# A change to a kernel

A Trainium2 kernel in raw Bass. Each change is traced through the code before it is run; then its result is given, and at the end why.

## The inputs

From the reference program:

~~~python
D_MODEL = 1024
BATCH = 1
SEQ = 256
DEPTH = 2
HEAD_DIM = 64
N_HEADS = D_MODEL // HEAD_DIM
H_DSA = N_HEADS // 2
H_FOX = N_HEADS - H_DSA
D_LATENT = D_MODEL // 8
H_IDX = 8
D_IDX = 64
TOPK_MAX = 256
Q_BLOCK = 128
D_FF = ((8 * D_MODEL // 3 + 127) // 128) * 128
N_BUCKETS = 32
MAX_DISTANCE = 128
EPS = 1e-6
NEG = -1e30
kernel_name = 'hybrid_dsa_fox_macaron'
_drawn_inputs = setup_inputs
def setup_inputs(seed: int = 0) -> dict:
    key = jax.random.key(seed)
    ks = jax.random.split(key, 20)
    in_width = H_DSA * HEAD_DIM + D_LATENT + H_IDX * D_IDX + D_IDX + H_IDX + 3 * H_FOX * HEAD_DIM + H_FOX
    f32 = jnp.float32
    def nrm(k, shape, fan_in):
        return jax.random.normal(k, shape, f32) * (fan_in ** -0.5)
    def gain(k, shape):
        return 1.0 + 0.05 * jax.random.normal(k, shape, f32)
    return {
        'x': jax.random.normal(ks[0], (BATCH, SEQ, D_MODEL), f32),
        'ffn1_norm': gain(ks[1], (DEPTH, D_MODEL)),
        'ffn1_gate': nrm(ks[2], (DEPTH, D_MODEL, D_FF), D_MODEL),
        'ffn1_up': nrm(ks[3], (DEPTH, D_MODEL, D_FF), D_MODEL),
        'ffn1_down': nrm(ks[4], (DEPTH, D_FF, D_MODEL), D_FF),
        'mix_norm': gain(ks[5], (DEPTH, D_MODEL)),
        'w_in': nrm(ks[6], (DEPTH, D_MODEL, in_width), D_MODEL),
        'b_forget': 2.0 + 3.0 * jax.random.uniform(ks[7], (DEPTH, H_FOX), f32),
        'ckv_norm': gain(ks[8], (DEPTH, D_LATENT)),
        'w_uk': nrm(ks[9], (DEPTH, D_LATENT, H_DSA, HEAD_DIM), D_LATENT),
        'w_uv': nrm(ks[10], (DEPTH, D_LATENT, H_DSA, HEAD_DIM), D_LATENT),
        'w_out': nrm(ks[11], (DEPTH, D_MODEL, D_MODEL), D_MODEL),
        'ffn2_norm': gain(ks[12], (DEPTH, D_MODEL)),
        'ffn2_gate': nrm(ks[13], (DEPTH, D_MODEL, D_FF), D_MODEL),
        'ffn2_up': nrm(ks[14], (DEPTH, D_MODEL, D_FF), D_MODEL),
        'ffn2_down': nrm(ks[15], (DEPTH, D_FF, D_MODEL), D_FF),
        'rel_bias': 0.5 * jax.random.normal(ks[16], (N_BUCKETS, H_DSA), f32),
        'final_norm': gain(ks[17], (D_MODEL,)),
    }
def setup_inputs(seed=0):
    import zlib
    import numpy as np
    out = dict(_drawn_inputs(seed))
    spreads = {}
    factors = {}
    for name, (base, spread) in spreads.items():
        noise = np.random.default_rng([zlib.crc32(name.encode()), seed]).standard_normal(out[name].shape)
        drawn = base * np.exp(spread * noise) if base else spread * noise
        out[name] = __import__('jax').numpy.asarray(drawn.astype(out[name].dtype))
    for name, factor in factors.items():
        out[name] = (out[name] * factor).astype(out[name].dtype)
    return out
~~~

## The kernel

This version passes the check below. Parts that the changes do not touch are left out, as marked.

~~~python
from contextlib import ExitStack
import numpy as np
import concourse.bass as bass
from concourse import mybir
F32 = mybir.dt.float32
F32R = mybir.dt.float32r
BF16 = mybir.dt.bfloat16
ALU = mybir.AluOpType
ACT = mybir.ActivationFunctionType
P = 128
D = 1024
S = 256
S3 = 3 * P
DEPTH = 2
NB = S // P
KT = D // P
HD = 64
NH = 8
TOPK = S // 4
DFF = ((8 * D // 3 + P - 1) // P) * P
NF = DFF // P
NBUCKET = 32
MAXDIST = 128
EPS = 1e-6
# ... lines 25 to 29 left out
UNIT = 1024
FRONT = 2 * UNIT
CHUNK = 3 * UNIT
MIXC = 12
LC = 2 * NF + MIXC
NCHUNK = DEPTH * LC
TAB = 384
TINY = 8
KW = HD + 2 * NH
MIX_USED = [(KT * (P + KW), TINY), (FRONT, UNIT), (FRONT, UNIT), (FRONT, UNIT), (FRONT, UNIT), (FRONT, UNIT),
            (FRONT, TINY), (FRONT, UNIT), (UNIT, TINY), (FRONT, UNIT), (FRONT, UNIT), (UNIT, UNIT)]
NEXT = [(MIX_USED[0], MIX_USED[1][0]), ((FRONT, UNIT), FRONT)] * (DEPTH - 1) + [(MIX_USED[0], MIX_USED[1][0]), ((0, 0), 0)]
KI, QI, KA, QA, FX = 0, 1, 5, 9, 13
NFEAT = 21
# ... lines 44 to 50 left out
C_CM = C_GN + DEPTH * NG
# ... lines 52 to 55 left out
def trunk(nc, x, stream, final_gain, consts, rel_bias, out, table):
    with ExitStack() as ctx:
        def sb(name, shape, dt=F32):
            return ctx.enter_context(nc.sbuf_tensor(name, shape, dt))
# ... lines 60 to 64 left out
        X = sb("X", [P, NB, D])
# ... lines 66 to 74 left out
        ms = sb("ms", [P, NB])
        rstd = sb("rstd", [P, NB])
        mhalf = sb("mhalf", [P, NB])
        fgain = sb("fgain", [P, D])
# ... lines 79 to 81 left out
        hhi = sb("hhi", [P, 2, S], F32R)
        hlo = sb("hlo", [P, 2, S], F32R)
# ... lines 84 to 87 left out
        feat = sb("feat", [P, NFEAT, S])
        xn = feat[:, NFEAT - 9:NFEAT - 1, :].rearrange("p a t -> p (a t)").rearrange("p (b d) -> p b d", b=NB)
        val = sb("val", [P, NB, D])
        gsum, usum, glo, ulo = (val[:, i // 2, i % 2 * 512:i % 2 * 512 + 512].rearrange("p (a t) -> p a t", a=2)
                                for i in range(4))
# ... lines 93 to 100 stand in the diff
        mz = sb("mz", [P, NB, NH])
        ez = sb("ez", [P, NB, NH])
        lz = sb("lz", [P, NB, NH])
        logf = sb("logf", [P, NB, NH])
        logf_hi = sb("logf_hi", [P, NB, NH], F32R)
# ... lines 106 to 129 left out
        gains_all = cst[:, C_GN:C_CM].rearrange("p (l g) -> p l g", l=DEPTH)
# ... lines 131 to 135 left out
        onehot_r = ohi[0:NBUCKET, 0:2, :].rearrange("p a t -> p (a t)")[:, 0:TAB]
        rbhi, rblo = (olo[0:NBUCKET, 0, i * NH:(i + 1) * NH] for i in range(2))
        tab = prT[0:NH, 0, :]
        ps = ctx.enter_context(nc.psum_tensor("ps", [P, 8, 512], F32))
        GU = 4
        ROWS_FFN, ROWS_MIX = 2, 7
# ... lines 142 to 150 stand in the diff
        tlo = [t[:, i, :] for t in (ur, ht) for i in range(2)]
        tsum = [val[:, i // 2, D // 2 + i % 2 * S:D // 2 + (i % 2 + 1) * S] for i in range(4)]
        front_in, back_in = sems("front_in0 front_in1"), sems("back_in0 back_in1")
        lead_in, x_in = sems("lead_in0 lead_in1 lead_in2"), sems("x_in0 x_in1")
        lead_hi, id_in = sems("lead_hi id_in")
        table_in, const_in, rb_in, fgain_in = sems("table_in const_in rb_in fgain_in")
        table_out, bias_in, out_done = sems("table_out bias_in out_done")
        half_set, nident_set, rb_set, tab_mm, tab_sb = sems(
            "half_set nident_set rb_set tab_mm tab_sb")
        hi_front, hi_back = sems("hi_front hi_back")
        w_front, w_back = sems("w_front w_back")
        front_done, back_done = sems("front_done back_done")
        x_ready, ss_out, ms_out, rstd_out, diag_out, rows_mm, rows_out = sems(
            "x_ready ss_out ms_out rstd_out diag_out rows_mm rows_out")
# ... lines 165 to 167 left out
        sig_out, hg_out, h_out, hhi_out, hlo_out, acc_mm = sems("sig_out hg_out h_out hhi_out hlo_out acc_mm")
        feat_mm, feat_out, ka_out, qi_out, wo_mm = sems("feat_mm feat_out ka_out qi_out wo_mm")
        tlo_out, tsum_out, scaled_out = sems("tlo_out tsum_out scaled_out")
        part_out, xg_out, fin_act = sems("part_out")[0], sems("xg_out0 xg_out1"), sems("fin_act")[0]
# ... lines 172 to 184 left out
        (fin_out,) = sems("fin_out")
# ... lines 186 to 193 left out
        def _(sp):
            sp.dma_start(X[:, 0, :], x[:, 0, :]).then_inc(x_in[0], 16)
            sp.dma_start(X[:, 1, :], x[:, 1, :]).then_inc(x_in[1], 16)
            for g, at in ((0, slice(0, 512)), (1, slice(512, UNIT)), (2, slice(UNIT, FRONT))):
                sp.dma_start(raw[:, 0, at], stream[0, :, at]).then_inc(lead_in[g], 16)
            def load_front(s, i):
                sp.dma_start(raw[:, s, 0:FRONT], stream[bass.ds(i * 2 + s, 1), :, 0:FRONT].rearrange(
                    "a p n -> (a p) n")).then_inc(front_in[s], 16)
            def load_back(s, i):
                sp.dma_start(raw[:, s, FRONT:CHUNK], stream[bass.ds(i * 2 + s, 1), :, FRONT:CHUNK].rearrange(
                    "a p n -> (a p) n")).then_inc(back_in[s], 16)
            def reload(i):
                for s in range(2):
                    sp.wait_ge(w_front, (i * 2 + s - 1) * 2)
                    load_front(s, i)
                    sp.wait_ge(w_back, i * 2 + s - 1)
                    load_back(s, i)
            load_front(1, 0)
            load_back(0, 0)
            load_back(1, 0)
            sp.dma_start(cst[:, C_CM:C_U], consts[:, C_CM:C_U]).then_inc(const_in, 16)
            sp.dma_start(tri_raw, consts[:, C_U:NC]).then_inc(tri_in, 16)
# ... lines 216 to 227 stand in the diff
            nc.gpsimd.memset(mhalf[:], -0.5).then_inc(half_set, 1)
            pool.wait_ge(half_set, 1)
            def power(n):
                for b in range(NB):
                    pool.wait_ge(ms_out, n * NB + b + 1)
                    nc.gpsimd.tensor_tensor(rstd[:, b:b + 1], ms[:, b:b + 1], mhalf[:, b:b + 1],
                                            ALU.pow).then_inc(rstd_out, 1)
            def split_front(l, m, half):
                k = NF + m
                s, at = k % 2, slice(half * UNIT, (half + 1) * UNIT)
# ... lines 238 to 241 left out
            def split_back(l, k):
                s, at = k % 2, slice(FRONT, CHUNK)
                if chunk(l, k):
                    pool.wait_ge(w_back, chunk(l, k))
                pool.wait_ge(hi_back, chunk(l, k) + 1)
                nc.gpsimd.tensor_tensor(wlo[:, s, at], raw[:, s, at], whi[:, s, at].bitcast(F32),
                                        ALU.subtract).then_inc(w_back, 1)
            def scale(l, t0, t1):
                for t in range(t0, t1):
                    pool.wait_ge(tsum_out, l * NWIDE + (t + 1))
                    nc.gpsimd.tensor_tensor(feat[:, QA + t, :], tsum[t % 4], rows[:, :], ALU.mult).then_inc(scaled_out, 1)
            def share(l, hh):
# ... lines 254 to 257 left out
                for b, at, m in ((0, slice(0, P), P), (1, slice(P, S3), S)):
                    t = nc.gpsimd.tensor_tensor(pr[:, s, at], pr[:, s, at], rinv[:, b, hh:hh + 1].to_broadcast([P, m]),
                                                ALU.mult)
# ... lines 261 to 263 left out
            nc.gpsimd.tensor_copy(rbhi, rb).then_inc(rb_set, 1)
            nc.gpsimd.tensor_copy(onehot_r, onehot).then_inc(rb_set, 1)
            pool.wait_ge(rb_set, 2)
            nc.gpsimd.tensor_tensor(rblo, rb, rbhi.bitcast(F32), ALU.subtract).then_inc(rb_set, 1)
            up = slice(UNIT, FRONT)
            pool.wait_ge(lead_in[2], 16)
            nc.gpsimd.tensor_copy(whi[:, 0, up], raw[:, 0, up]).then_inc(hi_front, 2)
            pool.wait_ge(hi_front, 2)
            pool.wait_ge(w_front, 1)
            nc.gpsimd.tensor_tensor(wlo[:, 0, up], raw[:, 0, up], whi[:, 0, up].bitcast(F32), ALU.subtract
# ... lines 274 to 282 stand in the diff
                power(l * 3 + 1)
                pool.wait_ge(cms_out, l + 1)
                nc.gpsimd.tensor_tensor(crstd[:, :], cms[:, :], mhalf[:, :], ALU.pow).then_inc(crstd_out, 1)
                split_front(l, 4, 0)
# ... lines 287 to 289 left out
                split_back(l, NF + 4)
# ... lines 291 to 295 left out
                for hh in range(2 * NH):
# ... lines 297 to 300 left out
                    if hh in (1, 3):
                        nc.gpsimd.tensor_tensor(decay[:, :, (hh - 1) * P:hh * P], decay[:, :, hh // 2 * P + P:hh // 2 * P + S],
                                                cmask[:, P:S].unsqueeze(1).to_broadcast([P, NH, P]), ALU.add
# ... lines 304 to 306 left out
            pool.wait_ge(x_ready, LAST * 2 * NB + 2)
            nc.gpsimd.tensor_tensor(xg[0], X[:, 0, 512:D], fgain[:, 512:D], ALU.mult).then_inc(xg_out[0], 1)
            power(LAST)
        @block.scalar
        def _(act):
            def split_front(l, k, i=0, used=FRONT):
                act.wait_ge(front_in[k % 2], front_arrivals(l, k, i))
                for at in (slice(0, used // 2), slice(used // 2, used)):
                    nc.scalar.copy(whi[:, k % 2, at], raw[:, k % 2, at]).then_inc(hi_front, 1)
            def split_back(l, k, i=0, used=UNIT):
                act.wait_ge(back_in[k % 2], arrivals(l, k, i))
                nc.scalar.copy(whi[:, k % 2, FRONT:FRONT + used],
                               raw[:, k % 2, FRONT:FRONT + used]).then_inc(hi_back, 1)
            def squares(n, b):
                act.wait_ge(x_ready, n * (2 * NB) + (2 * b + 2))
                nc.scalar.activation(xn[:, b, :], X[:, b, :], ACT.Square,
                                     accum_out=ss[:, b:b + 1]).then_inc(ss_out, 1)
            def norm(n, g, l, first=False):
# ... lines 325 to 327 left out
                for k in range(KT):
                    if k % 2 == 0:
                        act.wait_ge(xt_mm, n * (KT // 2) + (k // 2 + 1))
                    nc.scalar.mul(xhi[:, k, :], ps[:, 4 + k // 2, S * (k % 2):S * (k % 2) + S],
# ... lines 332 to 336 left out
            def ffn(l, phase):
                k0 = phase * (NF + MIXC)
                def step(f, i=0, back=UNIT, front=FRONT):
                    s, n = f % 2, l * (2 * NF) + i * 2 + (phase * NF + f)
                    bank = GU + 2 * s
                    if f > 0:
                        act.wait_ge(gate_mm, n + 1)
                        nc.scalar.copy(glo[:, s, :], ps[:, bank, S:2 * S]).then_inc(glo_out, 1)
                    act.wait_ge(hg_out, n + 1)
                    nc.scalar.activation(sig[:, s, :], hg[:, s, :], ACT.Sigmoid).then_inc(sig_out, 1)
                    if 0 < f < NF - 1:
                        act.wait_ge(front_done, n + 1)
                        nc.scalar.copy(ulo[:, s, :], ps[:, bank + 1, S:2 * S]).then_inc(ulo_out, 1)
                    act.wait_ge(h_out, n + 1)
                    nc.scalar.copy(hhi[:, s, :], hf[:, s, :]).then_inc(hhi_out, 1)
                    if back:
                        if f > 0:
                            act.wait_ge(back_done, n)
                        split_back(l, k0 + f + 1, i, back)
                    if front:
                        act.wait_ge(front_done, n + 1)
                        split_front(l, k0 + f + 2, i, front)
                if (l, phase) == (0, 0):
                    act.wait_ge(tab_mm, 1)
                    nc.scalar.mul(tab, ps[0:NH, TABB, 0:TAB], 1.0 / SCALE).then_inc(tab_sb, 1)
                    act.wait_ge(tab_sb, 1)
                    act.dma_start(table[:, 0:TAB], tab).then_inc(table_out, 16)
# ... lines 364 to 368 left out
                if (l, phase) == (0, 0):
                    act.wait_ge(table_out, 16)
                    act.dma_start(table[:, TAB:P * TAB].rearrange("h (p y) -> h p y", y=TAB),
                                  table[:, 0:TAB].unsqueeze(1).to_broadcast([NH, P - 1, TAB])).then_inc(table_out, 16)
                (front, back), after = NEXT[l * 2 + phase]
                step(NF - 2, front=front)
                step(NF - 1, back=back, front=after)
            def mix(l):
                def front(m):
                    split_front(l, NF + m, used=MIX_USED[m][0] if m < MIXC else FRONT)
                def back(m):
                    split_back(l, NF + m, used=MIX_USED[m][1] if m < MIXC else UNIT)
                def probs(hh):
# ... lines 382 to 385 left out
                    nc.scalar.activation(pr[:, t, 0:P], lg[:, t, 0:P], ACT.Exp, bias=nm[:, t, 0:1],
                                         scale=-1.0, accum_out=rsum[:, 0, hh:hh + 1])
                    nc.scalar.activation(pr[:, t, P:S3], lg[:, t, P:S3], ACT.Exp, bias=nm[:, t, 1:2],
                                         scale=-1.0, accum_out=rsum[:, 1, hh:hh + 1]).then_inc(pr_out, 1)
# ... lines 390 to 395 left out
                if l == 0:
                    act.wait_ge(table_out, 32)
                    skew = table[:, P - 1:P - 1 + P * (TAB - 1)].rearrange("h (p y) -> p h y", y=TAB - 1)
                    act.dma_start(bias[:, :, :], skew[:, :, 0:S]).then_inc(bias_in, 16)
                    act.dma_start(fgain[:, :], final_gain).then_inc(fgain_in, 16)
                back(1)
                act.wait_ge(ct_out, l + 1)
                nc.scalar.activation(csq, ct, ACT.Square).then_inc(csq_out, 1)
# ... lines 404 to 414 left out
                nc.scalar.mul(ncum, ps[0:NH, SUM, 0:S], -1.0 / SCALE).then_inc(ncum_out, 1)
# ... lines 416 to 419 left out
                nc.scalar.mul(chi[:, :], cn, gains_all[:, l, G_CKV:G_CKV + 1]).then_inc(chi_out, 1)
# ... lines 421 to 449 left out
                for b in range(NB):
                    nc.scalar.copy(val[:, b, 0:D // 2], ps[:, b, :]).then_inc(va_out, 1)
# ... lines 452 to 466 left out
                for p in range(NPAIR + 2):
# ... lines 468 to 484 left out
                    if p == 4:
                        act.wait_ge(vf_mm, l * 2 * 4 + 2 * 4)
                        for b in range(NB):
                            nc.scalar.mul(val[:, b, D // 2:D], ps[:, VALB + b, :], rstd[:, b:b + 1]).then_inc(vf_out, 1)
# ... lines 489 to 506 left out
            act.dma_start(onehot, consts[0:NBUCKET, C_OH:C_OH + TAB]).then_inc(table_in, 16)
# ... lines 508 to 510 left out
            for l in range(DEPTH):
                norm(l * 3, G_FFN1, l, first=l == 0)
                if l == 0:
                    split_back(l, 0)
                ffn(l, 0)
                norm(l * 3 + 1, G_MIX, l)
                mix(l)
# ... lines 518 to 534 stand in the diff
                nc.tensor.matmul(out_, a[0], b[0], start=start, stop=False)
                nc.tensor.matmul(out_, a[0], b[1], start=False, stop=False)
                return nc.tensor.matmul(out_, a[1], b[0], start=False, stop=stop)
            def wide(bank, a, k):
                nc.tensor.matmul(ps[:, bank, :], a[0], xboth[:, k, :], start=k == 0, stop=False)
                return nc.tensor.matmul(ps[:, bank, 0:S], a[1], xhi[:, k, :], start=False, stop=k == KT - 1)
            def first(pairs, n):
                for k in range(KT):
                    pe.wait_ge(xhi_out, n + k + 1)
                    for out_, a in pairs:
                        nc.tensor.matmul(out_, a(k)[0], xhi[:, k, :], start=k == 0, stop=False)
                        nc.tensor.matmul(out_, a(k)[1], xhi[:, k, :], start=False, stop=False)
                for k in range(KT):
                    pe.wait_ge(xlo_out, n + k + 1)
# ... lines 549 to 554 stand in the diff
            def lead(n):
                def lead_w(part, g, k):
                    return part[:, 0, g * UNIT + k * P:g * UNIT + (k + 1) * P]
                def gate_low(k):
                    nc.tensor.matmul(ps[:, 0, 0:S], lead_w(wlo, 0, k), xhi[:, k, :], start=False, stop=False)
                for k in range(KT):
                    if k % 4 == 0:
# ... lines 562 to 568 stand in the diff
                        gate_low(2 * k - KT)
                        gate_low(2 * k - KT + 1)
                gate_low(KT - 2)
                gate_low(KT - 1)
                pe.wait_ge(hi_front, 2)
                for k in range(KT):
                    nc.tensor.matmul(ps[:, 1, 0:S], lead_w(whi, 1, k), xhi[:, k, :], start=k == 0, stop=False)
                for k in range(KT):
                    pe.wait_ge(xlo_out, n + k + 1)
                    if k == KT - 2:
                        pe.wait_ge(w_front, 2)
                        for m in range(KT):
                            nc.tensor.matmul(ps[:, 1, 0:S], lead_w(wlo, 1, m), xhi[:, m, :], start=False, stop=False)
# ... lines 582 to 591 stand in the diff
                at = slice(0, S) if b is None else slice(b * P, (b + 1) * P)
                return xhi[:, k, at], xlo[:, k, at]
            def front_here(l, k, i=0, half=1):
                pe.wait_ge(w_front, chunk(l, k, i) * 2 + (half + 1))
            def back_here(l, k, i=0):
                pe.wait_ge(w_back, chunk(l, k, i) + 1)
            def norm(n):
                for b in range(NB):
                    for k in range(KT):
                        if k % 4 == 0:
                            pe.wait_ge(x_ready, n * (2 * NB) + (2 * b + k // 4 + 1))
                        t = nc.tensor.transpose(ps[:, 4 + k // 2, S * (k % 2) + b * P:S * (k % 2) + (b + 1) * P],
                                                X[:, b, k * P:(k + 1) * P], ident)
# ... lines 605 to 608 left out
            def spread(bank):
                for part in (diag_hi, diag_lo):
                    t = nc.tensor.matmul(ps[:, bank, 0:S], ones[:, :], part[:, :, :].rearrange("p b t -> p (b t)"),
                                         start=part is diag_hi, stop=part is diag_lo)
                return t
            def spread_rows(n, bank):
                pe.wait_ge(diag_out, n + 1)
                spread(bank).then_inc(rows_mm, 1)
            def ffn(l, phase):
                k0 = phase * (NF + MIXC)
                def up(f, i=0):
                    s, n = f % 2, l * (2 * NF) + i * 2 + (phase * NF + f)
                    if f == 0:
                        if (l, phase) == (0, 0):
# ... lines 623 to 629 stand in the diff
                                         l * (3 * KT) + 2 * phase * KT)
                        gate.then_inc(gate_mm, 1)
                        up.then_inc(front_done, 1)
                        return
                    for g in range(2):
                        if f >= 3:
                            if g == 0:
                                pe.wait_ge(gsum_out, l * (2 * NF - 2) + i * 2 + (phase * (NF - 1) + f - 2))
                            else:
                                pe.wait_ge(usum_out, l * (2 * NF - 4) + i * 2 + (phase * (NF - 2) + f - 2))
                        front_here(l, k0 + f, i, g)
                        for k in range(KT):
                            if f == 1 and g == 0 and k == KT // 2:
                                spread_rows(l * 3 + 2 * phase, ROWS_FFN)
                            if f == NF - 1 and g == 1:
                                t = three(ps[:, GU + 2 * s + 1, 0:S], w(s, UNIT + k * P, P), xt(k), k == 0, k == KT - 1)
# ... lines 646 to 648 left out
                def down(f, i=0):
                    s, n = f % 2, l * (2 * NF) + i * 2 + (phase * NF + f)
                    back_here(l, k0 + f, i)
                    pe.wait_ge(hlo_out, n + 1)
                    for b in range(NB):
                        h = (hhi[:, s, b * P:(b + 1) * P], hlo[:, s, b * P:(b + 1) * P])
                        for j in range(2):
                            t = three(ps[:, 2 * b + j, :], h, w(s, FRONT + j * 512, 512), f == 0, f == NF - 1)
# ... lines 657 to 662 stand in the diff
                    pe.wait_ge(tab_sb, 1)
                down(0)
                with pe.Fori(0, NF // 2 - 2) as i:
                    up(2, i)
                    down(1, i)
                    up(3, i)
                    down(2, i)
# ... lines 670 to 677 stand in the diff
                    return m % 2
                def back(m):
                    back_here(l, NF + m)
                    return m % 2
                def tile(j, s, at, midway=None, bank=GU):
                    if QI + 2 <= j < QA:
                        pe.wait_ge(qi_out, l * NQI + (j - 2))
                    elif j >= QA + NWIDE + 2:
                        pe.wait_ge(feat_out, l * NTILE + (j - QA - NWIDE))
                    elif j >= QA + NWIDE:
                        pe.wait_ge(tsum_out, l * NWIDE + (j - QA - 1))
                    for k in range(KT):
                        if midway and k == KT // 2:
                            midway()
                        t = three(ps[:, bank + j % 2, 0:S], w(s, at + k * P, P), xt(k), k == 0, k == KT - 1)
                    t.then_inc(feat_mm, 1)
                def wide_tile(t, s, at):
                    if t < 2:
                        pe.wait_ge(ka_out, l * (QA - KA) + (t + 3))
                    elif t < 4:
# ... lines 698 to 703 left out
                def value(u, b, s, at):
                    for kk in range(2):
                        t = three(ps[:, VALB + b, :], xt(2 * u + kk, b), w(s, at + kk * 512, 512),
                                  2 * u + kk == 0, 2 * u + kk == KT - 1)
                    t.then_inc(vf_mm, 1)
                def project(k, b, s, at):
                    a = ohi[:, k, b * P:(b + 1) * P], olo[:, k, b * P:(b + 1) * P]
                    for j in range(2):
                        t = three(ps[:, 2 * b + j, :], a, w(s, at + j * 512, 512), k == 0, k == KT - 1)
                        if k == KT - 1 and j == 0:
                            t.then_inc(acc_mm, 1)
                    t.then_inc(wo_mm, 1)
                def logits(p):
# ... lines 717 to 722 left out
                    elif g:
# ... lines 724 to 727 left out
                    for i in range(2):
                        rows = slice(HD * i, HD * i + HD)
                        nc.tensor.matmul(ps[:, LOGB + i, 0:P], feat[rows, q, 0:P], feat[rows, key, 0:P],
                                         start=g == 1, stop=True, skip_group_check=True)
                    for i in range(2):
                        rows = slice(HD * i, HD * i + HD)
                        nc.tensor.matmul(ps[:, LOGB + i, P:S3], feat[rows, q, P:S], feat[rows, key, :],
                                         start=g == 1, stop=True, skip_group_check=True).then_inc(qk_mm, 1)
# ... lines 736 to 742 left out
                def attend(p):
# ... lines 744 to 748 left out
                    for i in range(2):
                        v = slice((2 * p + i) * HD, (2 * p + i + 1) * HD)
                        nc.tensor.matmul(ps[i * HD:(i + 1) * HD, PVB, 0:S], val[:, 0, v], prT[:, i, 0:S],
                                         start=True, stop=False)
                    for i in range(2):
                        v = slice((2 * p + i) * HD, (2 * p + i + 1) * HD)
# ... lines 755 to 778 left out
                tile(QI + 2, back(1), FRONT)
                pe.wait_ge(tri_set, 1)
                pe.wait_ge(logf_lo_out, l + 1)
                for b in range(NB):
                    for part in (logf_hi, logf_lo):
                        t = nc.tensor.matmul(ps[0:NH, SUM, b * P:S], part[:, b, :], tri[:, b, b * P:S],
                                             start=(b, part is logf_hi) == (0, True), stop=(b, part is logf_lo) == (1, True))
# ... lines 786 to 788 left out
                def index(h2, bank):
# ... lines 790 to 792 left out
                    for i in range(2):
                        rows = slice(HD * i, HD * i + HD)
                        nc.tensor.matmul(ps[:, bank + i, 0:P], feat[rows, QI + h2, 0:P], feat[rows, KI, 0:P],
# ... lines 796 to 922 left out
            for l in range(DEPTH):
# ... lines 924 to 930 left out
        def _(dve):
            def split_front(l, k, i=0, used=FRONT, halves=(0, 1)):
                for half in halves:
                    s, at = k % 2, slice(half * (used // 2), (half + 1) * (used // 2))
# ... lines 935 to 937 left out
            def split_back(l, k, i=0, used=UNIT):
                s, at = k % 2, slice(FRONT, FRONT + used)
                dve.wait_ge(hi_back, chunk(l, k, i) + 1)
                nc.vector.tensor_tensor(wlo[:, s, at], raw[:, s, at], whi[:, s, at].bitcast(F32),
                                        ALU.subtract).then_inc(w_back, 1)
# ... lines 943 to 945 left out
            def mean(n, b):
                dve.wait_ge(ss_out, n * NB + b + 1)
                nc.vector.tensor_scalar(ms[:, b:b + 1], ss[:, b:b + 1], 1.0 / D, EPS, ALU.mult, ALU.add
                                        ).then_inc(ms_out, 1)
            def diagonal_low(r):
                for b in range(NB):
                    t = nc.vector.scalar_tensor_tensor(out=diag_lo[:, b, :], in0=ident, scalar=r[:, b:b + 1],
                                                       in1=diag_hi[:, b, :].bitcast(F32), op0=ALU.mult, op1=ALU.subtract)
                return t
            def norm(n, g, l, k, bank, first=False):
                if first:
                    for i in range(2):
                        at = slice(i * 512, (i + 1) * 512)
# ... lines 959 to 963 left out
                for t in range(KT):
                    if t % 2 == 0:
                        dve.wait_ge(xhi_out, n * KT + (t + 2))
                    nc.vector.scalar_tensor_tensor(
                        out=xlo[:, t, :], in0=ps[:, 4 + t // 2, S * (t % 2):S * (t % 2) + S],
                        scalar=gains_all[:, l, g + t:g + t + 1], in1=xhi[:, t, :].bitcast(F32),
                        op0=ALU.mult, op1=ALU.subtract).then_inc(xlo_out, 1)
# ... lines 971 to 977 left out
                for b in range(NB):
                    dve.wait_ge(rstd_out, n * NB + b + 1)
                    t = nc.vector.tensor_scalar(diag_hi[:, b, :], ident, rstd[:, b:b + 1], None, ALU.mult)
                t.then_inc(diag_hi_out, 1)
                dve.wait_ge(diag_hi_out, n + 1)
                diagonal_low(rstd).then_inc(diag_out, 1)
                split_front(l, k, halves=(1,))
                dve.wait_ge(rows_mm, n + 1)
                nc.vector.tensor_copy(rows[:, :], ps[:, bank, 0:S]).then_inc(rows_out, 1)
                dve.wait_ge(rows_out, n + 1)
            def residual(b, j, factor):
                at = slice(j * 512, (j + 1) * 512)
                nc.vector.scalar_tensor_tensor(out=X[:, b, at], in0=ps[:, 2 * b + j, :], scalar=factor,
                                               in1=X[:, b, at], op0=ALU.mult, op1=ALU.add).then_inc(x_ready, 1)
            def ffn(l, phase):
                k0 = phase * (NF + MIXC)
                def step(f, i=0, back=UNIT, front=FRONT):
                    s, n = f % 2, l * (2 * NF) + i * 2 + (phase * NF + f)
                    dve.wait_ge(gate_mm, n + 1)
                    if f == 0:
                        nc.vector.tensor_tensor(hg[:, s, :], ps[:, 0, 0:S], rows[:, :], ALU.mult).then_inc(hg_out, 1)
                    else:
                        m, bank = l * (2 * NF - 2) + i * 2 + (phase * (NF - 1) + f), GU + 2 * s
                        dve.wait_ge(glo_out, m)
                        nc.vector.tensor_tensor(gsum[:, s, :], ps[:, bank, 0:S], glo[:, s, :], ALU.add).then_inc(gsum_out, 1)
                        dve.wait_ge(gsum_out, m)
                        nc.vector.tensor_tensor(hg[:, s, :], gsum[:, s, :], rows[:, :], ALU.mult).then_inc(hg_out, 1)
                    dve.wait_ge(hg_out, n + 1)
                    nc.vector.tensor_tensor(ur[:, s, :], hg[:, s, :], rows[:, :], ALU.mult).then_inc(ur_out, 1)
                    dve.wait_ge(sig_out, n + 1)
                    dve.wait_ge(ur_out, n + 1)
                    nc.vector.tensor_tensor(ht[:, s, :], ur[:, s, :], sig[:, s, :], ALU.mult).then_inc(ht_out, 1)
# ... lines 1010 to 1012 left out
                    else:
                        u = l * (2 * NF - 4) + i * 2 + (phase * (NF - 2) + f)
                        dve.wait_ge(ulo_out, u)
                        nc.vector.tensor_tensor(usum[:, s, :], ps[:, bank + 1, 0:S], ulo[:, s, :], ALU.add
# ... lines 1017 to 1020 left out
                    nc.vector.tensor_tensor(hf[:, s, :], ht[:, s, :], up, ALU.mult).then_inc(h_out, 1)
                    dve.wait_ge(hhi_out, n + 1)
                    nc.vector.tensor_tensor(hlo[:, s, :], hf[:, s, :], hhi[:, s, :].bitcast(F32), ALU.subtract
                                            ).then_inc(hlo_out, 1)
                    if (f, phase) == (0, 0):
                        dve.wait_ge(w_back, chunk(l, 0) + 1)
                    if back:
                        split_back(l, k0 + f + 1, i, back)
                    if front:
                        split_front(l, k0 + f + 2, i, front)
                step(0)
                step(1)
                with dve.Fori(0, NF // 2 - 2) as i:
                    step(2, i)
                    step(3, i)
# ... lines 1036 to 1041 stand in the diff
                dve.wait_ge(back_done, l * (2 * NF) + (phase + 1) * NF)
                residual(1, 1, 0.5)
            def mix(l):
                def front(m, halves=(0, 1)):
                    split_front(l, NF + m, used=MIX_USED[m][0] if m < MIXC else FRONT, halves=halves)
                def back(m):
                    split_back(l, NF + m, used=MIX_USED[m][1] if m < MIXC else UNIT)
                def take(r0, r1):
                    ats = slice(0, P), slice(P, S3)
                    for r in range(r0, r1):
                        n = l * (2 * NB * (TOPK // 8)) + 2 * NB * r
                        for b in range(NB):
                            if r:
                                wait_apart(top_step, n - NB + (b + 1), b)
                            elif b == 0:
# ... lines 1057 to 1062 left out
                def maxima(hh):
                    g, h = divmod(hh, NH)
                    s, bank = hh % 4, LOGB + hh % 2
# ... lines 1066 to 1068 left out
                    for b, at, n in ((0, slice(0, P), P), (1, slice(P, S3), S)):
                        add = bias[:, h, S - n:S] if g == 0 else decay[:, h, at]
                        t = nc.vector.tensor_tensor_reduce(lg[:, s, at], ps[:, bank, at], add, -SCALE, -LOWEST,
                                                           ALU.add, ALU.min, nm[:, s, b:b + 1])
# ... lines 1073 to 1080 left out
                def tile_out(j, bank=GU):
                    dve.wait_ge(feat_mm, l * NFEAT + j + 1)
                    nc.vector.tensor_tensor(feat[:, j, :], ps[:, bank + j % 2, 0:S], rows[:, :], ALU.mult
                                            ).then_inc(feat_out, 1)
                def tile_sum(t):
# ... lines 1086 to 1088 left out
                    nc.vector.tensor_tensor(tsum[t % 4], ps[:, TILEB[t % 4], 0:S], tlo[t % 4], ALU.add
# ... lines 1090 to 1092 left out
                nc.vector.tensor_tensor(ct, ps[:, CB, 0:S], rows[:, :], ALU.mult).then_inc(ct_out, 1)
                dve.wait_ge(feat_mm, l * NFEAT + KI + 1)
                nc.vector.tensor_copy(wft, ps[0:KW, KIB, 0:S]).then_inc(wft_out, 1)
                for half in (slice(0, HD), slice(HD, P)):
                    t = nc.vector.tensor_tensor(feat[half, KI, :], ps[0:HD, KIB, 0:S], rows[0:HD, :], ALU.mult)
# ... lines 1098 to 1100 left out
                for b in range(NB):
                    at = b * 2 * NH
                    nc.vector.tensor_scalar(wf[:, b, :], ps[:, WFB, at:at + NH], rstd[:, b:b + 1],
                                            rstd[:, b:b + 1], ALU.mult, ALU.mult)
                    t = nc.vector.scalar_tensor_tensor(out=zf[:, b, :], in0=ps[:, WFB, at + NH:at + 2 * NH],
                                                       scalar=rstd[:, b:b + 1], in1=gains_all[:, l, G_BF:G_BF + NH],
                                                       op0=ALU.mult, op1=ALU.add)
# ... lines 1108 to 1110 left out
                nc.vector.scalar_tensor_tensor(out=az[:], in0=zf[:], scalar=-1.0, in1=zf[:], op0=ALU.mult,
                                               op1=ALU.max).then_inc(az_out, 1)
                dve.wait_ge(css_mm, l + 1)
                nc.vector.tensor_scalar(cms[:, :], ps[:, CB, 0:NB], 1.0 / P, EPS, ALU.mult, ALU.add).then_inc(cms_out, 1)
# ... lines 1115 to 1123 left out
                for b in range(NB):
                    t = nc.vector.tensor_scalar(diag_hi[:, b, :], ident, crstd[:, b:b + 1], None, ALU.mult)
# ... lines 1126 to 1130 left out
                nc.vector.tensor_tensor(cn, ct, ps[:, CB, 0:S], ALU.mult).then_inc(cn_out, 1)
                dve.wait_ge(chi_out, l + 1)
                nc.vector.scalar_tensor_tensor(out=clo[:], in0=cn, scalar=gains_all[:, l, G_CKV:G_CKV + 1],
                                               in1=chi[:].bitcast(F32), op0=ALU.mult, op1=ALU.subtract
                                               ).then_inc(clo_out, 1)
                front(3)
                for h in range(NH):
# ... lines 1138 to 1140 left out
                    for b, at, n in ((0, slice(0, P), P), (1, slice(P, S3), S)):
                        t = nc.vector.scalar_tensor_tensor(
                            out=score[:, at], in0=relu[:, h % 4, at], scalar=wf[:, b, h:h + 1],
                            in1=score[:, at] if h else cmask[:, S - n:S], op0=ALU.mult, op1=ALU.add)
# ... lines 1145 to 1211 left out
                dve.wait_ge(acc_mm, l * 8 + 4)
# ... lines 1213 to 1215 left out
                dve.wait_ge(acc_mm, l * 8 + 5)
# ... lines 1217 to 1222 left out
            nc.vector.tensor_scalar(nident[:], ident, NEG, None, ALU.mult).then_inc(nident_set, 1)
            for b in range(NB):
                dve.wait_ge(x_in[b], 16)
                nc.vector.memset(spare[:, b:b + 1], 0.0).then_inc(x_ready, 2)
            for l in range(DEPTH):
                norm(l * 3, G_FFN1, l, 1, ROWS_FFN, first=l == 0)
                ffn(l, 0)
                norm(l * 3 + 1, G_MIX, l, NF + 1, ROWS_MIX)
                mix(l)
# ... lines 1232 to 1259 stand in the diff
        return dist
    ratio = MAXDIST // exact
    steps = sum(dist ** exact >= exact ** exact * ratio ** k for k in range(1, exact + 1))
    return min(exact + steps, NBUCKET - 1)
def shape_constants():
    c = np.zeros((P, NC + TAB), np.float32)
# ... lines 1266 to 1271 left out
    for y in range(TAB):
# ... lines 1273 to 1277 left out
def lay_out(a):
    f = np.float32
    stream = np.zeros((DEPTH, LC, P, CHUNK), f)
    for name, at in (("ffn1", 0), ("ffn2", NF + MIXC)):
        stream[:, at:at + NF, :, 0:UNIT] = by_k(a[name + "_gate"], P)
        stream[:, at:at + NF, :, UNIT:FRONT] = by_k(a[name + "_up"], P)
        stream[:, at:at + NF, :, FRONT:] = a[name + "_down"].reshape(DEPTH, NF, P, D)
    w = a["w_in"]
    hw = NH * HD
    at = np.cumsum([0, hw, P, NH * HD, HD, NH, hw, hw, hw, NH])
# ... lines 1288 to 1290 left out
    wo = a["w_out"].reshape(DEPTH, KT, P, D)
    place = {
        0: [np.concatenate([by_k(c, P)[:, 0], by_k(np.concatenate([ki, wi, fl], 2), KW)[:, 0]], 2)],
        1: [qi[:, 0], qi[:, 1], qi[:, 2]],
        2: [qi[:, 3], np.concatenate([a["w_uk"].reshape(DEPTH, P, hw), a["w_uv"].reshape(DEPTH, P, hw)], 2), qa[:, 0]],
# ... lines 1296 to 1305 left out
    for m, parts in place.items():
        for i, part in enumerate(parts):
            if part is not None:
                stream[:, NF + m, :, i * UNIT:i * UNIT + part.shape[2]] = part
    gains = np.zeros((P, DEPTH, NG), f)
    for name, col in (("ffn1_norm", G_FFN1), ("mix_norm", G_MIX), ("ffn2_norm", G_FFN2)):
        gains[:, :, col:col + KT] = a[name].reshape(DEPTH, KT, P).transpose(2, 0, 1)
# ... lines 1313 to 1316 left out
    return {
        "x": np.ascontiguousarray(a["x"].reshape(NB, P, D).transpose(1, 0, 2)),
        "stream": stream.reshape(NCHUNK, P, CHUNK),
        "final_gain": np.ascontiguousarray(np.broadcast_to(a["final_norm"][None], (P, D))),
# ... lines 1321 to 1323 left out
def kernel(**inputs):
# ... lines 1325 to 1329 left out
    out = nc.dram_tensor("out", (NB, P, D), F32, kind="ExternalOutput").ap()
    table = nc.dram_tensor("table", (NH, P * TAB), F32, kind="Internal").ap()
    trunk(nc, *args, out, table)
    r = run_bass_kernel_spmd(nc, [arrays], core_ids=[0])
    return r.results[0]["out"].reshape(1, S, D)
~~~

## The check

Each version is built for the chip and then run in the instruction-level simulator with its race detector on. The run must end, and the outputs must be finite and agree with the reference within bounds. A version can fail by a data race, a semaphore race, a deadlock, NaN or inf, wrong values, a read of memory that it has not written, or a refusal by the build. The simulator fills memory that was never written with NaN and refuses most reads of bytes that still belong to an earlier tile.

## Change 1, to the kernel above

~~~diff
--- before.py
+++ after.py
@@ -93,8 +93,8 @@
         wft = decay[0:KW, 1, 0:S]
         ncum = decay[0:NH, 2, 0:S]
         xg = [val[:, b, 512:D] for b in range(NB)]
-        ssh = sb("ssh", [P, NB, 2])
-        part = sb("part", [P, NB])
+        ssh = sb("ssh", [P, 2 * NB + 1])
+        part = sb("part", [P, NB + 1])
         wf = sb("wf", [P, NB, NH])
         zf = sb("zf", [P, NB, NH])
         az = sb("az", [P, NB, NH])
@@ -142,9 +142,11 @@
         CB = 2
         KIB = 0
         TABB = 3
-        WARMB = 3
+        WARMB = 2
         WFB = 3
         SUM = 1
+        LAST_PIECES = [(b, slice(j * 512, (j + 1) * 512)) for b, j in ((0, 0), (0, 1), (1, 0))] + [
+            (1, slice(512, 768)), (1, slice(768, D))]
         LOGB, TURNB, PVB, FILLB, VALB = 6, 5, 4, 2, 0
         NPAIR = NH
         TILEB = 5, 4, 3, 2
@@ -216,12 +218,13 @@
             reload(1)
             with sp.Fori(2, NCHUNK // 2) as i:
                 reload(i)
+            sp.wait_ge(fin_out, 1)
+            sp.dma_start(out[0, :, 0:512], xn[:, 0, 0:512]).then_inc(out_done, 16)
             sp.wait_ge(fin_act, 1)
-            sp.wait_ge(fin_out, 1)
-            sp.dma_start(out[0, :, :], xn[:, 0, :]).then_inc(out_done, 16)
+            sp.dma_start(out[0, :, 512:D], xn[:, 0, 512:D]).then_inc(out_done, 16)
             sp.wait_ge(fin_out, 2)
-            sp.dma_start(out[1, :, 0:512], xn[:, 1, 0:512]).then_inc(out_done, 16)
-            sp.wait_ge(out_done, 16 * 3)
+            sp.dma_start(out[1, :, 512:D], xn[:, 1, 512:D]).then_inc(out_done, 16)
+            sp.wait_ge(out_done, 16 * 4)
         @block.gpsimd
         def _(pool):
             nc.gpsimd.memset(mone[:], -1.0)
@@ -274,9 +277,12 @@
                                     ).then_inc(w_front, 1)
             LAST = DEPTH * 3
             for l in range(DEPTH):
+                if l:
+                    split_back(l, 0)
                 power(l * 3)
-                pool.wait_ge(diag_out, l * 3 + 1)
-                split_back(l, 0)
+                if l == 0:
+                    pool.wait_ge(diag_out, l * 3 + 1)
+                    split_back(l, 0)
                 if l == 0:
                     pool.wait_ge(tri_in, 16)
                     nc.gpsimd.tensor_copy(tri[:, :, :].rearrange("p b t -> p (b t)"), tri_raw).then_inc(tri_set, 1)
@@ -518,17 +524,15 @@
                 norm(l * 3 + 2, G_FFN2, l)
                 ffn(l, 1)
             n = DEPTH * 3
-            for b in range(NB):
-                for j in range(2):
-                    at = slice(j * 512, (j + 1) * 512)
-                    act.wait_ge(x_ready, n * 2 * NB + (2 * b + j + 1))
-                    nc.scalar.activation(xn[:, b, at], X[:, b, at], ACT.Square, accum_out=ssh[:, b, j:j + 1]).then_inc(ss_out, 1)
-            for b in range(NB):
+            for i, (b, at) in enumerate(LAST_PIECES):
+                act.wait_ge(x_ready, n * 2 * NB + (i + 1))
+                nc.scalar.activation(xn[:, b, at], X[:, b, at], ACT.Square, accum_out=ssh[:, i:i + 1]).then_inc(ss_out, 1)
+            for b, at in ((0, slice(512, D)), (1, slice(0, 512))):
                 act.wait_ge(xg_out[b], 1)
                 act.wait_ge(rstd_out, n * NB + b + 1)
-                nc.scalar.mul(xn[:, b, 512:D], xg[b], rstd[:, b:b + 1]).then_inc(fin_act, 1)
+                nc.scalar.mul(xn[:, b, at], xg[b], rstd[:, b:b + 1]).then_inc(fin_act, 1)
             act.wait_ge(fin_act, 2)
-            act.dma_start(out[1, :, 512:D], xn[:, 1, 512:D]).then_inc(out_done, 16)
+            act.dma_start(out[1, :, 0:512], xn[:, 1, 0:512]).then_inc(out_done, 16)
         @block.tensor
         def _(pe):
             def three(out_, a, b, start, stop):
@@ -549,6 +553,10 @@
                     last = [nc.tensor.matmul(out_, a(k)[0], xlo[:, k, :], start=False, stop=k == KT - 1)
                             for out_, a in pairs]
                 return last
+            def relative_bias():
+                pe.wait_ge(rb_set, 3)
+                nc.tensor.matmul(ps[0:NH, TABB, 0:TAB], rbhi, onehot_r, start=True, stop=False)
+                nc.tensor.matmul(ps[0:NH, TABB, 0:TAB], rblo, onehot_r, start=False, stop=True).then_inc(tab_mm, 1)
             def idle(n):
                 for _ in range(n):
                     nc.tensor.matmul(ps[:, WARMB, 0:S], chi[:, 0:P], chi[:, :], start=True, stop=True)
@@ -562,7 +570,9 @@
                         pe.wait_ge(lead_hi, k // 4 + 1)
                     pe.wait_ge(xhi_out, n + k + 1)
                     nc.tensor.matmul(ps[:, 0, 0:S], lead_w(whi, 0, k), xhi[:, k, :], start=k == 0, stop=False)
-                    if k < KT // 2:
+                    if k == KT // 2 - 1:
+                        relative_bias()
+                    elif k < KT // 2:
                         idle(1)
                     elif k < KT - 1:
                         pe.wait_ge(w_front, 1)
@@ -582,10 +592,6 @@
                     last = [nc.tensor.matmul(ps[:, g, 0:S], lead_w(whi, g, k), xlo[:, k, :], start=False, stop=k == KT - 1)
                             for g in range(2)]
                 return last
-            def relative_bias():
-                pe.wait_ge(rb_set, 3)
-                nc.tensor.matmul(ps[0:NH, TABB, 0:TAB], rbhi, onehot_r, start=True, stop=False)
-                nc.tensor.matmul(ps[0:NH, TABB, 0:TAB], rblo, onehot_r, start=False, stop=True).then_inc(tab_mm, 1)
             def w(s, at, n):
                 return whi[:, s, at:at + n], wlo[:, s, at:at + n]
             def xt(k, b=None):
@@ -623,7 +629,6 @@
                             gate, up = lead(0)
                             gate.then_inc(gate_mm, 1)
                             up.then_inc(front_done, 1)
-                            relative_bias()
                             return
                         front_here(l, k0)
                         gate, up = first([(ps[:, g, 0:S], lambda k, g=g: w(0, g * UNIT + k * P, P)) for g in range(2)],
@@ -657,6 +662,29 @@
                             if f == NF - 1 and (b, j) != (1, 1):
                                 t.then_inc(acc_mm, 1)
                     t.then_inc(back_done, 1)
+                def piece(f, b, j, c0=0, c1=512):
+                    s, at = f % 2, slice(b * P, (b + 1) * P)
+                    out_, (whole, low) = ps[:, 2 * b + j, c0:c1], w(s, FRONT + j * 512 + c0, c1 - c0)
+                    high, open_ = hhi[:, s, at], c1 - c0 < 512
+                    nc.tensor.matmul(out_, high, whole, start=False, stop=False, skip_group_check=open_)
+                    nc.tensor.matmul(out_, high, low, start=False, stop=False, skip_group_check=open_)
+                    return nc.tensor.matmul(out_, hlo[:, s, at], whole, start=False, stop=f == NF - 1,
+                                            skip_group_check=open_)
+                def last_downs():
+                    n, f = l * (2 * NF) + (phase * NF + NF), NF - 1
+                    back_here(l, k0 + NF - 2)
+                    pe.wait_ge(hlo_out, n - 1)
+                    piece(f - 1, 0, 0)
+                    piece(f - 1, 0, 1)
+                    back_here(l, k0 + f)
+                    pe.wait_ge(hlo_out, n)
+                    for j in range(2):
+                        piece(f, 0, j).then_inc(acc_mm, 1)
+                    piece(f - 1, 1, 0)
+                    piece(f, 1, 0).then_inc(acc_mm, 1)
+                    piece(f - 1, 1, 1).then_inc(back_done, 1)
+                    piece(f, 1, 1, 0, 256).then_inc(acc_mm, 1)
+                    piece(f, 1, 1, 256, 512).then_inc(back_done, 1)
                 up(0)
                 up(1)
                 if (l, phase) == (0, 0):
@@ -670,8 +698,11 @@
                 up(NF - 2)
                 down(NF - 3)
                 up(NF - 1)
-                down(NF - 2)
-                down(NF - 1)
+                if (l, phase) == (DEPTH - 1, 1):
+                    last_downs()
+                else:
+                    down(NF - 2)
+                    down(NF - 1)
             def mix(l):
                 def front(m, half=1):
                     front_here(l, NF + m, 0, half)
@@ -1036,6 +1067,8 @@
                 (front, back), after = NEXT[l * 2 + phase]
                 step(NF - 2, front=front)
                 step(NF - 1, back=back if phase == 0 else 0, front=0)
+                if (l, phase) == (DEPTH - 1, 1):
+                    return
                 for b, j in ((0, 0), (0, 1), (1, 0)):
                     dve.wait_ge(acc_mm, l * 8 + 5 * phase + (2 * b + j + 1))
                     residual(b, j, 0.5)
@@ -1232,28 +1265,43 @@
                 norm(l * 3 + 2, G_FFN2, l, NF + MIXC + 1, ROWS_FFN)
                 ffn(l, 1)
             n = DEPTH * 3
-            def first_half(b):
+            def last_residual(i):
+                b, at = LAST_PIECES[i]
+                if i < 4:
+                    dve.wait_ge(acc_mm, (DEPTH - 1) * 8 + 5 + (i + 1))
+                else:
+                    dve.wait_ge(back_done, DEPTH * 2 * NF)
+                bank = 2 * b + at.start // 512
+                nc.vector.scalar_tensor_tensor(out=X[:, b, at], in0=ps[:, bank, at.start % 512:(at.stop - 1) % 512 + 1],
+                                               scalar=0.5, in1=X[:, b, at], op0=ALU.mult, op1=ALU.add).then_inc(x_ready, 1)
+            def mean_first(b):
                 dve.wait_ge(ss_out, n * NB + 2 * b + 1)
-                nc.vector.tensor_scalar(part[:, b:b + 1], ssh[:, b, 0:1], 1.0 / D, EPS, ALU.mult, ALU.add
+                nc.vector.tensor_scalar(part[:, b:b + 1], ssh[:, 2 * b:2 * b + 1], 1.0 / D, EPS, ALU.mult, ALU.add
                                         ).then_inc(part_out, 1)
-            def whole(b):
-                dve.wait_ge(ss_out, n * NB + 2 * b + 2)
-                dve.wait_ge(part_out, b + 1)
-                nc.vector.scalar_tensor_tensor(out=ms[:, b:b + 1], in0=ssh[:, b, 1:2], scalar=1.0 / D,
-                                               in1=part[:, b:b + 1], op0=ALU.mult, op1=ALU.add).then_inc(ms_out, 1)
-            def close(b):
+            def mean_add(i, out_, in1, parts, done):
+                dve.wait_ge(ss_out, n * NB + (i + 1))
+                dve.wait_ge(part_out, parts)
+                nc.vector.scalar_tensor_tensor(out=out_, in0=ssh[:, i:i + 1], scalar=1.0 / D, in1=in1,
+                                               op0=ALU.mult, op1=ALU.add).then_inc(done, 1)
+            def close(b, at):
                 dve.wait_ge(rstd_out, n * NB + b + 1)
-                nc.vector.scalar_tensor_tensor(out=xn[:, b, 0:512], in0=X[:, b, 0:512], scalar=rstd[:, b:b + 1],
-                                               in1=fgain[:, 0:512], op0=ALU.mult, op1=ALU.mult).then_inc(fin_out, 1)
-            first_half(0)
-            whole(0)
-            first_half(1)
+                nc.vector.scalar_tensor_tensor(out=xn[:, b, at], in0=X[:, b, at], scalar=rstd[:, b:b + 1],
+                                               in1=fgain[:, at], op0=ALU.mult, op1=ALU.mult).then_inc(fin_out, 1)
+            last_residual(0)
+            last_residual(1)
+            mean_first(0)
+            last_residual(2)
+            mean_add(1, ms[:, 0:1], part[:, 0:1], 1, ms_out)
+            last_residual(3)
+            last_residual(4)
             dve.wait_ge(fgain_in, 16)
-            dve.wait_ge(x_ready, n * 2 * NB + 2 * NB)
-            nc.vector.tensor_tensor(xg[1], X[:, 1, 512:D], fgain[:, 512:D], ALU.mult).then_inc(xg_out[1], 1)
-            whole(1)
-            close(0)
-            close(1)
+            dve.wait_ge(x_ready, n * 2 * NB + 5)
+            close(0, slice(0, 512))
+            mean_first(1)
+            mean_add(3, part[:, 2:3], part[:, 1:2], 2, part_out)
+            mean_add(4, ms[:, 1:2], part[:, 2:3], 3, ms_out)
+            nc.vector.tensor_tensor(xg[1], X[:, 1, 0:512], fgain[:, 0:512], ALU.mult).then_inc(xg_out[1], 1)
+            close(1, slice(512, D))
 def bucket(dist):
     dist, exact = max(dist, 0), NBUCKET // 2
     if dist < exact:
~~~

### Trace

1. The hunks, in order.
- `ssh` becomes [P, 5] and `part` [P, 3].
- `WARMB` moves from bank 3 to 2. `LAST_PIECES` holds five pieces, the last two being X[:,1,512:768] and X[:,1,768:1024].
- SP makes three output stores instead of two whole or half ones, waiting `fin_out` and `fin_act`. The total becomes 64.
- Pool: `split_back(l, 0)` moves before `power(l*3)` for l=1.
- ACT: five Square pieces, and the two final multiplies take other halves.
- PE: `relative_bias` moves into `lead`, at k=3.
- PE: `piece` and `last_downs` replace the last two `down` calls in banks 0 to 3, using `acc_mm` and `back_done`.
- DVE: the last `ffn` returns early. `last_residual`, `mean_first`, `mean_add` and `close` form the tail.

2. Small buffers. Squares write ssh columns 0..4. `mean_first(0)` reads column 0, `mean_add(1)` column 1, `mean_first(1)` column 2 (`2 * b`), then `mean_add(3)` and `mean_add(4)` follow. With n=6 and NB=2 the waits on `ss_out` are 13, 14, 15, 16 and 17. Six earlier norms give 12 and the five Squares give 13..17, so each wait names its own column. `part_out` reaches 1 and 2 by the two `mean_first` calls and 3 by `mean_add(3)`; the consumers wait 1, 2 and 3. `ms_out` reaches 13 and then 14, as `power(6)` expects. The statistics are fully counted.

3. `x_ready`. The initial count is 4 and six sublayers add 4 each, the last adding 5: before the tail 24, after it 29. ACT waits 25..29 for pieces 0..4. Pool waits 26 for X[:,0,512:D], which is piece 1. DVE waits 29 before `close(0, ...)`. Column slices: piece 3 gives `at.start % 512` = 0 and (767 % 512)+1 = 256; piece 4 gives 256 and 512. All inside bank 3, and disjoint.

4. Does an output store read a half that its wait does not cover? `close(0, slice(0, 512))` is `fin_out` 1 and feeds out[0, 0:512]. ACT's b=0 multiply writes 512:D, `fin_act` 1. `close(1, slice(512, D))` is `fin_out` 2. ACT's b=1 multiply writes 0:512 from xg[1], now formed from X[:,1,0:512] and `fgain[:, 0:512]`; ACT waits `fin_act` 2 before its store. Four stores give 64. WAW on xn against the Squares: rstd 13 follows `ss_out` 14, and rstd 14 follows 17. No half is missed.

5. xg[1] lies on `ulo` (val[:,1,512:1024]). The last `ulo` is written by ACT for f=NF-2, and DVE has waited `ulo_out` and read it earlier in its own queue. The later write is behind that read, and between the two DVE waits for its own `x_ready` 29, raised after that read.

6. Pool's early `split_back(1, 0)`: can it deadlock or overwrite weights in use? chunk(1,0)=56, slot 0; its former user is chunk 54, read by `down(NF-2)`. ACT's `step(NF-1, back=back...)` with NEXT[1] back=UNIT waits `back_done` at n, meaning NF-1 downs of that phase, before copying whi and raising `hi_back` to 57. Pool waits `hi_back` 57 and `w_back` 56, neither of which depends on `power(3)`. DVE's first step waits `w_back` 57 before its own increment. No cycle, and the slot is free.

7. `relative_bias` at k=3 waits `rb_set` 3. Pool raises that before its `whi` copy, needing only the small loads, and nothing from PE. It writes bank 3; `idle` now writes bank 2, so it does not destroy the table. ACT reads after `tab_mm` 1, and PE waits `tab_sb` before `down(0)` starts banks 2 and 3. `spread_rows` uses bank 2 after the idles in PE order. Other calls to `idle` are not all printed, and are not judged.

8. `last_downs` values. Each of banks 0..3 gets f-1 and f contributions, three products each, with start=False onto open groups. Bank 3 for f is cut into columns 0:256 and 256:512, so all 512 columns are covered. `hlo_out` n-1 and n, and `back_here` for both chunks, precede their uses. Bits stay set, so accumulation is right.

9. Counts: `acc_mm` before the phase is 8+5=13; pieces (0,0), (0,1), (1,0) and (1,1,0:256) raise it to 14, 15, 16 and 17. `last_residual(3)` waits 8+5+4=17. `back_done` gets NF-1 from `piece(f - 1, 1, 1)` and NF from the closing piece; `last_residual(4)` waits 4·NF. ACT's `step(NF-2)` needs only NF-2 of that phase, already given by `down(NF-3)`. No hang.

10. What does PE do while piece 3 is evacuated? PE: `piece(f, 1, 1, 0, 256).then_inc(acc_mm, 1)`, then at once `piece(f, 1, 1, 256, 512).then_inc(back_done, 1)`, three matmuls into `ps[:, 3, 256:512]` on 128 partitions. DVE, released at 17, runs `in0=ps[:, 3, 0:256]` on 128 partitions. The columns are disjoint, but the bank is one: 512 fp32 make one 2 KiB bank. No PE wait stands between the two pieces, and DVE does not wait for the final `back_done`. The Trainium skill's PSUM page states that a TensorE write and a VectorE read of one bank and quadrant at the same time collide even at disjoint columns, and that ordering is owed by bank.

11. Can an earlier wait hold DVE back until PE finishes? Before `last_residual(3)` stand `last_residual(2)` (`acc_mm` 16) and `mean_add(1)` (`ss_out` 14, `part_out` 1). All depend on banks 0 to 2 and on ACT, none on the last PE piece. At most they delay DVE by timing, which is no order. The earlier tail let DVE enter bank 3 only after `back_done` at its full value; that protection survives only for piece 4. The overlap stays open.

12. Weighing: sums, stores, counters and slot reuse trace clean, and no deadlock or wrong value appears. The one fault is the unordered pair in bank 3: DVE's read of columns 0:256 against PE's matmuls into 256:512. A detector that keeps to banks should report it; a pass would need it to compare bytes only. The forecast is a PSUM bank conflict.

Verdict before the run: it fails with a data race (chance of passing: 30 in 100).

### Result

The version failed with a data race.

~~~text
PsumBankConflict: PSUM bank conflict (core 0): DVE READ(ps) and the earlier PE WRITE(ps) both use PSUM bank 3, partitions 0-31, and nothing orders them: the earlier instruction is PE instruction #5457 and engine DVE is only synchronized with PE instructions through #5454.
Prior Instruction I-4683 :  PE Matmult out=[dt.float32@ps_set+1792:[[4096, 128], [1, 256]]] in=[dt.float32r@whi_set+5888:[[6144, 128], [1, 256]], dt.float32r@hlo_set+384:[[512, 128], [1, 128]]] start_tensor_calc=False stop_tensor_calc=True tile_size=(128, 128) tile_position=(0, 0)  update:S[back_done]++1
Current Instruction I-6315 : DVE TensorScalarPtr wait:S[acc_mm]>=17 out=[dt.float32@X_set+1536:[[2048, 128], [1, 256]]] in=[dt.float32@ps_set+1536:[[4096, 128], [1, 256]], 0.5, dt.float32@X_set+1536:[[2048, 128], [1, 256]]] op0=AluOpType.mult reverse0=False op1=AluOpType.add reverse1=False apply_transpose=False is_tensor_scalar_addr=False is_scalar_tensor_tensor=True is_tensor_tensor_scan=False negate_second_output=False  update:S[x_ready]++1
~~~

## Trying a fix

Step 10 found it: DVE's read at `acc_mm` 17 is `last_residual(3)`; PE #5457, raising `back_done`, closes columns 256:512, and DVE is covered only through #5454. The repair here orders bank 3's first read after that matmul; the existing final `back_done` wait supplies this without stalling PE.

~~~diff
--- before.py
+++ after.py
@@ -1268,5 +1268,5 @@
             def last_residual(i):
                 b, at = LAST_PIECES[i]
-                if i < 4:
+                if i < 3:
                     dve.wait_ge(acc_mm, (DEPTH - 1) * 8 + 5 + (i + 1))
                 else:
~~~

Pieces 3 and 4 both wait for `back_done` at `DEPTH * 2 * NF`, raised by PE's last matmul, so no bank 3 write remains. Banks 0 to 2 are each finished before their `acc_mm` count. The increment to 17 stays unwaited, which is harmless, and no cycle arises because PE awaits nothing from this tail. The remaining risk is a hidden fault in the tail after this read, or a group check on the bank closed in two halves; both look small. Chance of passing: 88 in 100.

The patched version stopped with an error in the simulator.

~~~text
RuntimeError: Attempt to read from psum tensor ps but that data is in the middle of an accumulation group. 
~~~

### A second try, on top of the first

The order fault is no longer reported; the first patch fell short on one it likely hid. The message names `ps` but no bank. Recounted, `piece(f, 0, 0)`, `piece(f, 0, 1)` and `piece(f, 1, 0)` end banks 0 to 2 over 512 columns with `stop=True` and the group check on. In bank 3 both closing calls cover 256 columns, so `open_` is true and all six matmuls pass `skip_group_check=True`. The 512-column group left open by `piece(f - 1, 1, 1)` is thus likely never closed in the check's record, and waiting for `back_done` does not change that. The two half calls of the change set it off. A repair must end the group with a checked, full-width `stop=True`. One `piece(f, 1, 1)` does; the half's `acc_mm` increment has no waiter since the first patch.

~~~diff
--- before.py
+++ after.py
@@ -684,6 +684,5 @@
                     piece(f, 1, 0).then_inc(acc_mm, 1)
                     piece(f - 1, 1, 1).then_inc(back_done, 1)
-                    piece(f, 1, 1, 0, 256).then_inc(acc_mm, 1)
-                    piece(f, 1, 1, 256, 512).then_inc(back_done, 1)
+                    piece(f, 1, 1).then_inc(back_done, 1)
                 up(0)
                 up(1)
~~~

The last call now covers columns 0:512 with `open_` false, the same form as the other three banks, so its `stop=True` should close bank 3. `back_done` still ends at `DEPTH * 2 * NF`, and `acc_mm` ends at 16, the highest count DVE waits for. The sums stay the same three products per column. Both 256-column residuals may still be cut on DVE. The remaining risk is a fault in the stores or statistics after these reads. Chance of passing: 90 in 100.

The patched version passed the check.

The last run confirms that the check accepts bank 3 when it is read after one checked closing call; the patched version was not run on a chip. The first patch cures the race. The second error alone does not prove which group was open; the pass after closing bank 3 in full supports the reading. The second try says that a repair must end the group with a checked, full-width call; that need is not shown, because its patch changes the width and the flag together and a checked half was not run. The second patch serves the check's record alone: the two half calls form the same sums, and the first patch already orders both reads after them. PE's early hand-over of columns 0:256 is given up; DVE's two 256-column residuals stay. A half in another bank would need its own accumulation.

## Why change 1 failed

Between two engines, ordering in PSUM is owed per bank and 32-partition quadrant, not per byte, as the run's report and the Trainium skill's PSUM page both state. Before the change, DVE entered bank 3 only after the last `down` had raised `back_done` in full.

A chip could be harmed too: the PSUM page reports a TensorE write against a VectorE read of one bank and quadrant as a collision even at disjoint columns, with wrong data read and status 1004. Whether these two would overlap in time is not run.

The second error has another rule: the check keeps a record of open accumulation groups and refuses a read inside one. The last run bears out that the two half-width closing calls, which pass `skip_group_check=True`, left bank 3's group open in that record, even with `stop=True` on both halves. It does not tell the flag from the width; the flag is the likely reason. This one belongs to the check's record: the PSUM page gives `last_mm` no observable effect on hardware.

The trace in hindsight. One summary line is false, without bearing on the verdict: step 1 says that ACT's two final multiplies take other halves, but only the one for b=1 moves, to 0:512; the one for b=0 keeps 512:D, as step 4 has it. Step 10 decided it, by asking what PE still does after the increment to 17 and comparing banks instead of columns. Step 11 rightly found no order in the earlier waits. The first result settles step 12's doubt about whether the checker keeps to banks, but its "The one fault" is false: the second run showed a group error as well. Step 8 follows the sums onto the open groups and never asks how bank 3's group is closed. Step 7's claim that `rb_set` needs "only the small loads" rests partly on left-out lines, and its doubt about other `idle` calls stays open in the print; the patched version keeps that code and passed.

To carry over. When a change splits a matmul output by columns so that another engine can start on the first part early, check whether both parts share a PSUM bank and quadrant; if they do, the read and the remaining matmuls must be ordered: either the reader waits for the last matmul into that bank and quadrant, or PE waits for the reader before it writes there again. A wait for the reader's own columns alone does not do this. Check also that an accumulation group opened by a matmul that the group check counts is closed by one that it counts.
